# A change to a kernel

A Trainium2 kernel in Tile for eight cores. Each change is traced through the code before it is run; then its result is given, and at the end why.

## The inputs

From the reference program:

~~~python
D_MODEL = 1024
BATCH = 1
SEQ = 256
DEPTH = 2
N_A = DEPTH // 2
N_B = DEPTH - N_A
N_HEADS = 8
HEAD_DIM = D_MODEL // (2 * N_HEADS)
V_DIM = 2 * HEAD_DIM
CONV_WIDTH = 3
N_GROUPS = 4
EXPERTS_PER_GROUP = 4
N_EXPERTS = N_GROUPS * EXPERTS_PER_GROUP
TOP_K = 2
D_EXPERT = D_MODEL // 2
Q_BLOCK = 128
EPS = 1e-6
NEG_INF = -1e30
kernel_name = "yoco_shortconv_diffattn_hmoe_adaln"
_drawn_inputs = setup_float32
def setup_float32(seed: int = 0) -> dict:
    key = jax.random.key(0)
    ks = iter(jax.random.split(key, 40))
    D = D_MODEL
    f32 = jnp.float32
    def nrm(shape, s):
        return jax.random.normal(next(ks), shape, f32) * s
    return {
        "x": nrm((BATCH, SEQ, D), 1.0),
        "c": nrm((BATCH, D), 1.0),
        "mod_w": nrm((DEPTH, D, 6 * D), 0.5 * D ** -0.5),
        "mod_b": nrm((DEPTH, 6 * D), 0.02),
        "norm_mix_g": 1.0 + nrm((DEPTH, D), 0.02),
        "norm_ffn_g": 1.0 + nrm((DEPTH, D), 0.02),
        "conv_in_w": nrm((N_A, D, 3 * D), D ** -0.5),
        "conv_w": nrm((N_A, CONV_WIDTH, D), CONV_WIDTH ** -0.5),
        "conv_b": nrm((N_A, D), 0.02),
        "conv_out_w": nrm((N_A, D, D), D ** -0.5),
        "kv_mod_w": nrm((D, 2 * D), 0.5 * D ** -0.5),
        "kv_mod_b": nrm((2 * D,), 0.02),
        "kv_norm_g": 1.0 + nrm((D,), 0.02),
        "kv_w": nrm((D, 2 * D), D ** -0.5),
        "q_w": nrm((N_B, D, D), D ** -0.5),
        "lam_q1": nrm((N_B, HEAD_DIM), 0.1),
        "lam_k1": nrm((N_B, HEAD_DIM), 0.1),
        "lam_q2": nrm((N_B, HEAD_DIM), 0.1),
        "lam_k2": nrm((N_B, HEAD_DIM), 0.1),
        "subln_g": 1.0 + nrm((N_B, V_DIM), 0.02),
        "o_w": nrm((N_B, D, D), D ** -0.5),
        "router_group_w": nrm((DEPTH, D, N_GROUPS), D ** -0.5),
        "router_group_b": nrm((DEPTH, N_GROUPS), 0.01),
        "router_exp_w": nrm((DEPTH, D, N_EXPERTS), D ** -0.5),
        "router_exp_b": nrm((DEPTH, N_EXPERTS), 0.01),
        "exp_w1": nrm((DEPTH, N_EXPERTS, D, D_EXPERT), D ** -0.5),
        "exp_w3": nrm((DEPTH, N_EXPERTS, D, D_EXPERT), D ** -0.5),
        "exp_w2": nrm((DEPTH, N_EXPERTS, D_EXPERT, D), D_EXPERT ** -0.5),
        "final_norm_g": 1.0 + nrm((D,), 0.02),
    }
def setup_float32(seed=0):
    import zlib
    import numpy as np
    out = dict(_drawn_inputs(seed))
    spreads = {}
    factors = {'norm_mix_g': 3.212,
     'norm_ffn_g': 3.769,
     'conv_b': 6.073,
     'kv_mod_b': 5.704,
     'kv_norm_g': 8.0,
     'lam_q1': 4.506,
     'lam_k1': 5.762,
     'lam_q2': 4.751,
     'lam_k2': 8.0,
     'subln_g': 7.807,
     'router_group_b': 6.49,
     'router_exp_b': 7.587,
     'final_norm_g': 2.743}
    for name, (base, spread) in spreads.items():
        noise = np.random.default_rng([zlib.crc32(name.encode()), seed]).standard_normal(out[name].shape)
        drawn = base * np.exp(spread * noise) if base else spread * noise
        out[name] = __import__('jax').numpy.asarray(drawn.astype(out[name].dtype))
    for name, factor in factors.items():
        out[name] = (out[name] * factor).astype(out[name].dtype)
    return out
def setup_inputs():
    return {k: jnp.asarray(v).astype(jnp.bfloat16) for k, v in setup_float32(0).items()}
~~~

## The kernel

This version passes the check below. Parts that the changes do not touch are left out, as marked.

~~~python
import math
from concourse import mybir
import concourse.bass as bass
ALL = ("core_a", "core_b", "hbm")
G = [list(range(8))]
BF = mybir.dt.bfloat16
F32 = mybir.dt.float32
F16 = mybir.dt.float16
ALU = mybir.AluOpType
AF = mybir.ActivationFunctionType
AX = mybir.AxisListType
EPS = 1e-6
LAMBDA_INIT = 0.8 - 0.6 * math.exp(-0.3)
CAP = 64
LIM = CAP
YS = 16.0
def input_shard_spec():
    return {
        "kv_mod_w": (None, ALL),
        "kv_mod_b": (ALL,),
        "conv_w": (None, None, ALL),
        "conv_b": (None, ALL),
        "conv_out_w": (None, None, ALL),
        "q_w": (None, None, ALL),
        "o_w": (None, None, ALL),
        "router_group_w": (None, ALL, None),
        "router_exp_w": (None, ALL, None),
    }
def kernel(tc, ins, outs):
    nc = tc.nc
    V, S, P, T = nc.vector, nc.scalar, nc.gpsimd, nc.tensor
    import contextlib
    with contextlib.ExitStack() as st:
        wp = st.enter_context(tc.sbuf_pool(name="wp", bufs=1))
        sb = st.enter_context(tc.sbuf_pool(name="sb", bufs=1))
        ps = st.enter_context(tc.psum_pool(name="ps", bufs=1))
        st.enter_context(tc.manual_schedule())
        def sbt(shape, dt, name, tag=None):
            return sb.tile(shape, dt, name=name, tag=tag or name)
        def p1(shape, dt=F32):
            return ps.tile(shape, dt, name="b1", tag="b1", bufs=8)
        x_sb = wp.tile([128, 2, 1024], BF, name="x_sb")
        c_sb = wp.tile([128, 8], BF, name="c_sb")
        parA = wp.tile([36, 128], BF, name="parA")
        parB = wp.tile([17, 128], BF, name="parB")
        mbr = wp.tile([1, 1792], BF, name="mbr")
        lam4 = wp.tile([4, 64], BF, name="lam4")
        modwa = [wp.tile([128, 8, 256], BF, name=f"modwa{l}", tag="modwa") for l in range(2)]
        modwb = [wp.tile([128, 8, 512], BF, name=f"modwb{l}", tag="modwb") for l in range(2)]
        kvmw = wp.tile([128, 8, 256], BF, name="kvmw")
        ciw = wp.tile([128, 8, 3, 128], BF, name="ciw")
        cow = wp.tile([128, 8, 128], BF, name="cow")
        w1 = [[wp.tile([128, 8, 512], BF, name=f"w1_{l}{e}") for e in range(2)] for l in range(2)]
        w3 = [[wp.tile([128, 8, 512], BF, name=f"w3_{l}{e}") for e in range(2)] for l in range(2)]
        w2 = [[wp.tile([128, 4, 1024], BF, name=f"w2_{l}{e}") for e in range(2)] for l in range(2)]
        qw = wp.tile([128, 8, 128], BF, name="qw")
        kvw = wp.tile([128, 8, 2, 128], BF, name="kvw")
        ow = wp.tile([128, 8, 128], BF, name="ow")
# ... lines 59 to 66 left out
        pid = nc.partition_id()
        LAG = 3
        bulk = []
        gate = [None]
        def dep(ins_, on):
            tc.add_manual_dep(ins_.ins, on.ins.name, mybir.DependencyInfo(mybir.DependencyClass.Sync, mybir.DependencyReason.DATA), reason="load order")
        def load(out, in_):
            d = nc.sync.dma_start(out=out, in_=in_)
            if len(bulk) >= LAG:
                dep(d, bulk[-LAG])
            if gate[0] is not None:
                dep(d, gate[0])
                gate[0] = None
            bulk.append(d)
        def small(out, in_):
            nc.sync.dma_start(out=out, in_=in_)
        def rows(ap):
            return ap.rearrange("(k p) n -> p k n", p=128)
        def expert(n, l, e):
            return ins[n][l, bass.ds(e, 1)].rearrange("o k n -> (o k) n")
        def load_moda(l):
            load(modwa[l][:], ins["mod_w"][l, :, bass.ds(pid * 256, 256)].rearrange("(p k) n -> p k n", p=128))
        def load_modb(l):
            m = ins["mod_w"][l, :, bass.ds(pid * 512 + 2048, 512)].rearrange("(p k) n -> p k n", p=128)
            for h in range(2):
                load(modwb[l][:, h * 4 : (h + 1) * 4, :], m[:, h * 4 : (h + 1) * 4, :])
        def load_ciw(i, k0=0, k1=8):
            load(ciw[:, k0:k1, i, :], rows(ins["conv_in_w"][0, :, bass.ds(pid * 128 + 1024 * i, 128)])[:, k0:k1, :])
        def load_cow(k0, k1):
            load(cow[:, k0:k1, :], rows(ins["conv_out_w"][0])[:, k0:k1, :])
        def load_kv(i):
            load(kvw[:, :, i, :], rows(ins["kv_w"][:, bass.ds(pid * 128 + 1024 * i, 128)]))
        def load_up(l, e, pieces=range(4)):
            for i in pieces:
                t, n, h = ((w1, "exp_w1"), (w3, "exp_w3"))[i // 2] + (i % 2,)
                load(t[l][e][:, h * 4 : (h + 1) * 4, :], rows(expert(n, l, pid * 2 + e))[:, h * 4 : (h + 1) * 4, :])
        def load_up_rows(l, e, i, k0, k1):
            t, n = ((w1, "exp_w1"), (w3, "exp_w3"))[i]
            load(t[l][e][:, k0:k1, :], rows(expert(n, l, pid * 2 + e))[:, k0:k1, :])
        def load_down(l, e, pieces=range(2)):
            for h in pieces:
                load(w2[l][e][:, h * 2 : (h + 1) * 2, :], rows(expert("exp_w2", l, pid * 2 + e))[:, h * 2 : (h + 1) * 2, :])
        def behind(ins_):
            gate[0] = ins_
        load_moda(0)
        load_ciw(1)
        load_ciw(2, 0, 4)
        S.dma_start(out=mbr[:, 0:256], in_=ins["mod_b"][0:1, bass.ds(pid * 256, 256)])
        S.dma_start(out=parA[0:16, :], in_=ins["norm_mix_g"].rearrange("l (j p) -> (l j) p", p=128))
        R_NM, R_CW, R_CB, R_NF = 0, 16, 19, 20
        ones_f = sbt([128, 128], F32, "ones_f")
        V.memset(ones_f[:], 1.0)
        ones_b = sbt([128, 128], BF, "ones_b")
# ... lines 120 to 137 left out
        salls = []
# ... lines 139 to 157 left out
        rw = wp.tile([128, 2, 20], BF, name="rw")
        rb = wp.tile([128, 2, 20], BF, name="rb")
        id_b = sbt([128, 128], BF, "id_b")
# ... lines 161 to 172 left out
        S.dma_start(out=mbr[:, 256:768], in_=ins["mod_b"][0:1, bass.ds(pid * 512 + 2048, 512)])
# ... lines 174 to 180 left out
        V.scalar_tensor_tensor(xsq[:, 1, :], x_sb[:, 1, :], 1.0, x_sb[:, 1, :], op0=ALU.mult, op1=ALU.mult, accum_out=xss[:, 1:2])
        def gemv(out, parts):
            tiles = [(w, b0, j) for w, b0, n in parts for j in range(n)]
            for i, (w, b0, j) in enumerate(tiles):
                T.matmul(out[:, i, :], mbr[:, b0 + j * 128 : b0 + (j + 1) * 128], one2[:], start=i == 0, stop=False)
            for h in range(2):
                for i, (w, b0, j) in enumerate(tiles):
                    for k in range(4 * h, 4 * h + 4):
                        T.matmul(out[:, i, :], w[:, k, j * 128 : (j + 1) * 128], cact[:, k, :], start=False, stop=k == 7 and i == len(tiles) - 1)
        def gather(pairs, inside=None):
            with tc.collective(replica_groups=G, shared_outs=[o for o, _ in pairs], sems=len(pairs)) as cc:
                if inside:
                    inside()
                for (o, i), sem in zip(pairs, cc.sems):
                    inc = cc.remote_dma_broadcast_einops(o, i, remote_sem=sem, repeat="R p f -> S p R f")
                    assert inc == 16
                for (o, i), sem in zip(pairs, cc.sems):
                    cc.wait_inc(sem, 16, acquire=[o])
        def warm(n):
            if not n:
                return
            wt = p1([128, 128])
            for _ in range(n):
                T.matmul(wt[:], ones_b[:], ones_b[:], start=True, stop=True)
# ... lines 205 to 249 left out
        for k in range(8):
            if k in (2, 6):
                S.activation(h0[:, k, :], xnT[:, k, :], AF.Identity, bias=b0[:, k : k + 1], scale=a0[:, k : k + 1])
            else:
                (P if k in (3, 7) else V).tensor_scalar(h0[:, k, :], xnT[:, k, :], a0[:, k : k + 1], b0[:, k : k + 1], op0=ALU.mult, op1=ALU.add)
        cwd = sbt([128, 3, 128], F16, "cwd")
        for w in range(3):
            V.tensor_scalar(cwd[:, w, :], id_h[:], fm[:, R_CW + w : R_CW + w + 1], None, op0=ALU.mult)
        cbs = sbt([128, 1], F32, "cbs")
        V.tensor_scalar(cbs[:], fm[:, R_CB : R_CB + 1], 1.0 / YS, None, op0=ALU.mult)
        L1 = {}
        def late_params():
            ptb = p1([128, 17], BF)
            T.transpose(ptb[:], parB[:], id_b[0:17, 0:17])
            fmB = sbt([128, 17], F32, "fmB")
            V.tensor_copy(fmB[:], ptb[:])
            V.tensor_copy(gown[:, 2:3], fmB[:, bass.ds(pid + 9, 1)])
            gsub = sbt([128, 1], F32, "gsub")
            V.tensor_scalar(gsub[:], fmB[:, 8:9], 1.0 - LAMBDA_INIT, None, op0=ALU.mult)
            lp4 = p1([64, 4], BF)
            T.transpose(lp4[:], lam4[:], id_b[0:4, 0:4])
            lt4 = sbt([64, 4], F32, "lt4")
            V.tensor_copy(lt4[:], lp4[:])
            lt = sbt([64, 2], F32, "lt")
            V.tensor_mul(lt[:], lt4[:, 0:2], lt4[:, 2:4])
            lsp = p1([128, 2])
            T.matmul(lsp[:], ones_f[0:64, :], lt[:], start=True, stop=True)
            le = sbt([128, 2], F32, "le")
            S.activation(le[:], lsp[:], AF.Exp)
            neglam = sbt([128, 1], F32, "neglam")
            V.scalar_tensor_tensor(neglam[:], le[:, 1:2], -LAMBDA_INIT, le[:, 0:1], op0=ALU.add, op1=ALU.subtract)
            L1.update(gsub=gsub, fmB=fmB, neglam=neglam)
        up = [p1([128, 256]) for _ in range(3)]
        korder = range(8)
        for i in (1, 2, 0):
            for k in korder:
                T.matmul(up[i][:], ciw[:, k, i, :], h0[:, k, :], start=k == 0, stop=k == 7)
        cg = sbt([128, 256], F32, "cg")
        S.activation(cg[:], up[1][:], AF.Copy, scale=1.0 / YS)
        V.tensor_mul(z[:, 2:258], up[2][:], cg[:])
        bg = sbt([128, 256], F32, "bg", tag="zc")
# ... lines 291 to 324 left out
        xT = sbt([128, 256], F32, "xT0", tag="x3T")
# ... lines 326 to 331 left out
        def own_columns(l, mb):
            own = sbt([128, 4], F32, f"own{l}")
            mc = sbt([128, 4, 8], F32, f"mc{l}")
            V.tensor_copy(mc[:].rearrange("p v k -> p (v k)").rearrange("p (r j) -> p r j", j=4), mb)
            V.tensor_copy(own[:], mc[:, :, bass.ds(pid, 1)].rearrange("p v o -> p (v o)"))
            L1[f"mc{l}"] = mc
            return own
        def ffn_params(l, own):
            arow = sbt([128, 1], F32, f"arow{l}")
            V.scalar_tensor_tensor(arow[:], own[:, 2:3], 1.0, gown[:, l : l + 1], op0=ALU.add, op1=ALU.mult)
            rws = sbt([128, 20], F32, f"rws{l}")
            V.tensor_scalar(rws[:], rw[:, l, :], arow[:], None, op0=ALU.mult)
            return arow, rws
        def ffn_shift(l, own):
            mc = L1[f"mc{l}"]
            def early():
                rf = rfs[l]
                cp = p1([128, 20])
                T.matmul(cp[:], own[:, 1:2].broadcast_to([128, 128]), rf[:], start=True, stop=True)
                lsb = sbt([128, 62], F32, f"lsb{l}")
                V.tensor_copy(lsb[:, 42:62], cp[:])
                return lsb
            def late(evac):
                bhl = sbt([128, 2, 8], BF, f"bhl{l}")
                V.tensor_copy(bhl[:, 0, :], mc[:, 1, :])
                V.tensor_sub(bhl[:, 1, :], mc[:, 1, :], bhl[:, 0, :])
                bp = p1([16, 128], BF)
                T.transpose(bp[:], bhl[:].rearrange("p a k -> p (a k)"), id_b[:])
                bT = sbt([16, 128], BF, f"bT{l}")
                evac()
                V.tensor_copy(bT[:], bp[:])
                return bT
            return early, late
        def project(allx, w):
            pp = p1([128, 256])
            for k in range(8):
                T.matmul(pp[:], w[:, k, :], allx[:, k, 0:256], start=k == 0, stop=k == 7)
            return pp
        def residual(pp, gate_ap, xold, name):
            xnew = sbt([128, 256], F32, name)
            V.scalar_tensor_tensor(xnew[:], pp[:], gate_ap, xold[:], op0=ALU.mult, op1=ALU.add)
            return xnew
        def overflow(l, xT, own, xall, pos, rstd, cwb):
            wu = w1[l][0], w3[l][0]
            wd = w2[l][0]
            pr = sbt([128, 2], F32, f"ov_pr{l}", tag="ov_pr")
            cwe = sbt([128, 2], F32, f"ov_cw{l}", tag="ov_cw")
            so = sbt([128, 2, CAP], F16, f"ov_so{l}", tag="ov_so")
            sx = sbt([128, 2, CAP], BF, f"ov_sx{l}", tag="ov_sx")
            tok = sbt([CAP, 8, 128], F16, f"ov_tok{l}", tag="m_hg")
            ho = sbt([128, 8, CAP], BF, f"ov_ho{l}", tag="zc")
            tho = sbt([CAP, 512], F32, f"ov_th{l}", tag="m_th")
            go = sbt([CAP, 512], F32, f"ov_go{l}", tag="m_gg")
            hido = sbt([CAP, 512], BF, f"ov_hid{l}", tag="cg")
            hidt = sbt([128, 4, CAP], BF, f"ov_hidt{l}", tag="m_sq")
            yo = sbt([CAP, 128], BF, f"ov_yo{l}", tag="ov_yo")
            sco = sbt([CAP, 256], BF, f"ov_sc{l}", tag="m_xa")
            shift = L1[f"mc{l}"][:, 1, :].unsqueeze(2).broadcast_to([128, 8, CAP])
            with tc.For_i(0, 16, 1) as e:
                for t_, n in ((wu[0], "exp_w1"), (wu[1], "exp_w3")):
                    nc.sync.dma_start(out=t_[:], in_=rows(expert(n, l, e)))
                nc.sync.dma_start(out=wd[:, :, 0:128], in_=rows(expert("exp_w2", l, e)[:, bass.ds(pid * 128, 128)]))
                V.tensor_scalar(pr[:], pos[:, :, bass.ds(e, 1)].rearrange("p t o -> p (t o)"), float(-LIM), None, op0=ALU.add)
                V.tensor_mul(cwe[:], cwb[:, :, bass.ds(e, 1)].rearrange("p t o -> p (t o)"), rstd[:])
                with tc.For_i(0, (256 - LIM + CAP - 1) // CAP, 1):
                    for t in range(2):
                        V.tensor_scalar(so[:, t, :], iota_b[:], pr[:, t : t + 1], rstd[:, t : t + 1], op0=ALU.is_equal, op1=ALU.mult)
                        V.tensor_scalar(sx[:, t, :], iota_b[:], pr[:, t : t + 1], cwe[:, t : t + 1], op0=ALU.is_equal, op1=ALU.mult)
                    V.tensor_scalar(pr[:], pr[:], float(-CAP), None, op0=ALU.add)
                    for q in range(2):
                        tkp = p1([CAP, 4, 128])
                        for t in range(2):
                            T.matmul(tkp[:], so[:, t, :], xall[:, 4 * q : 4 * q + 4, t * 128 : (t + 1) * 128], start=t == 0, stop=t == 1)
                        V.tensor_copy(tok[:, 4 * q : 4 * q + 4, :], tkp[:])
                    hpo = p1([128, 8, CAP], F16)
                    for k in range(8):
                        T.transpose(hpo[:, k, :], tok[:, k, :], id_h[0:CAP, 0:CAP])
                    V.tensor_tensor(ho[:], hpo[:], shift, op=ALU.add)
                    hpair = []
                    for w in wu:
                        h_ = p1([CAP, 512])
                        for k in range(8):
                            T.matmul(h_[:], ho[:, k, :], w[:, k, :], start=k == 0, stop=k == 7)
                        hpair.append(h_)
                    S.activation(tho[:], hpair[0][:], AF.Tanh, scale=0.5)
                    V.scalar_tensor_tensor(go[:], tho[:], 1.0, hpair[0][:], op0=ALU.add, op1=ALU.mult)
                    V.tensor_mul(hido[:], go[:], hpair[1][:])
                    htp = p1([128, 4, CAP], BF)
                    for j in range(4):
                        T.transpose(htp[:, j, :], hido[:, j * 128 : (j + 1) * 128], id_b[0:CAP, 0:CAP])
                    V.tensor_copy(hidt[:], htp[:])
                    yo_ = p1([CAP, 128])
                    for j in range(4):
                        T.matmul(yo_[:], hidt[:, j, :], wd[:, j, 0:128], start=j == 0, stop=j == 3)
                    V.tensor_copy(yo[:], yo_[:])
                    tpo = p1([CAP, 256], BF)
                    for t in range(2):
                        T.transpose(tpo[:, t * 128 : (t + 1) * 128], sx[:, t, :], id_b[:])
                    V.tensor_copy(sco[:], tpo[:])
                    opo = p1([128, 256])
                    T.matmul(opo[:], yo[:], sco[:], start=True, stop=True)
                    V.scalar_tensor_tensor(xT[:], opo[:], own[:, 3:4], xT[:], op0=ALU.mult, op1=ALU.add)
        def moe(l, xT, fp, x_loads, y_loads, pool_loads, after_a2a):
            own, arow, rws, shift_early, shift_late = fp
            sq = sbt([128, 256], BF, f"sq{l}", tag="m_sq")
            S.activation(sq[:], xT[:], AF.Square, scale=1.0 / 32)
            xa = sbt([128, 256], BF, f"xa{l}", tag="m_xa")
            V.tensor_scalar(xa[:], xT[:], arow[:], None, op0=ALU.mult)
            lsb = shift_early()
            lp = p1([128, 42])
            T.matmul(lp[:, 0:20], xT[:, 0:128], rws[:], start=True, stop=True)
            T.matmul(lp[:, 21:41], xT[:, 128:256], rws[:], start=True, stop=True)
            for t in range(2):
# ... lines 445 to 537 left out
            def build_sw(t):
                V.tensor_tensor(
                    sw[:, t],
                    iota_b[:].unsqueeze(1).broadcast_to([128, 16, CAP]),
                    pos[:, t, :].unsqueeze(2).broadcast_to([128, 16, CAP]),
                    op=ALU.is_equal,
                )
# ... lines 545 to 548 left out
            def up_mm(e, w):
                h_ = p1([128, 4, CAP])
                for j in range(4):
                    for k in range(8):
                        T.matmul(h_[:, j, :], w[:, k, j * 128 : (j + 1) * 128], hg[:, k, e * CAP : (e + 1) * CAP], start=k == 0, stop=k == 7)
                return h_
            def hidden(e):
                th = sbt([128, 4, CAP], F32, f"th{l}{e}", tag="m_th")
                S.activation(th[:], hh[e, 0][:], AF.Tanh, scale=0.5)
                gg = sbt([128, 4, CAP], F32, f"gg{l}{e}", tag="m_gg")
                V.scalar_tensor_tensor(gg[:], th[:], 1.0, hh[e, 0][:], op0=ALU.add, op1=ALU.mult)
                hid = sbt([128, 4, CAP], BF, f"hid{l}{e}", tag=f"m_hid{e}")
                V.tensor_mul(hid[:], gg[:], hh[e, 1][:])
                hids[e] = hid
            def combine_matrices():
                for h in range(4):
                    tp = p1([128, 2, 256], BF)
                    for r in range(2):
                        for t in range(2):
                            e = 2 * (h * 2 + r)
                            T.transpose(tp[:, r, t * 128 : (t + 1) * 128], sw[:, t, e : e + 2, :].rearrange("p e c -> p (e c)"), id_b[:])
                    (V.tensor_copy if h % 2 else S.copy)(sc[:, h * 2 : (h + 1) * 2, :], tp[:])
            def combine_weights():
                cwo = sbt([128, 2, 2], BF, f"cwo{l}", tag="m_cwo")
                V.tensor_copy(cwo[:], cwb[:, :, bass.ds(pid * 2, 2)])
                wsp = p1([128, 1])
                for e in range(2):
                    for t in range(2):
                        T.matmul(wsp[e * CAP : (e + 1) * CAP, :], sel[:, t, e, :], cwo[:, t, e : e + 1], start=t == 0, stop=t == 1)
                V.tensor_copy(ws[:], wsp[:])
            ws = sbt([128, 1], F32, f"ws{l}", tag="m_ws")
            yp = []
            def down_mm(e, js):
                if not yp:
                    yp.extend(p1([128, 256]) for _ in range(4))
                for n in range(4):
                    for j in js:
                        T.matmul(yp[n][e * CAP : (e + 1) * CAP, :], hids[e][:, j, :], w2[l][e][:, j, n * 256 : (n + 1) * 256], start=j == 0, stop=j == 3)
            hh[0, 0] = up_mm(0, w1[l][0])
            build_sw(0)
            hh[0, 1] = up_mm(0, w3[l][0])
            hidden(0)
            hh[1, 0] = up_mm(1, w1[l][1])
            build_sw(1)
            if l == 0:
                combine_weights()
                down_mm(0, range(4))
                hh[1, 1] = up_mm(1, w3[l][1])
                hidden(1)
                combine_matrices()
            else:
                hh[1, 1] = up_mm(1, w3[l][1])
                hidden(1)
                combine_weights()
                combine_matrices()
                down_mm(0, range(4))
            down_mm(1, (0, 1))
            down_mm(1, (2, 3))
            for n in range(4):
                dst = ys[:, 2 * n : 2 * n + 2, :].rearrange("p r f -> p (r f)")
                if n % 2:
                    i_ys = V.tensor_scalar(dst, yp[n][:], ws[:], None, op0=ALU.mult)
                else:
                    S.activation(dst, yp[n][:], AF.Copy, scale=ws[:])
            yr = sbt([128, 8, 128], BF, f"yr{l}", tag="m_yr")
            with tc.collective(replica_groups=G, shared_outs=[yr[:]], sems=1) as cc:
                inc = cc.remote_dma_broadcast_einops(yr[:], ys[:], remote_sem=cc.sems[0], rearrange="R P S F -> S P R F")
                cc.wait_inc(cc.sems[0], inc, acquire=[yr[:]])
            behind(i_ys)
            y_loads()
            n_most = nc.values_load(most[127:128, 0:1], min_val=0, max_val=256)
            with tc.If(n_most > LIM):
                overflow(l, xT, own, xall, pos, rstd, cwb)
            after_a2a()
            op_ = p1([128, 256])
            for r in range(8):
                T.matmul(op_[:], yr[:, r, :], sc[:, r, :], start=r == 0, stop=r == 7)
            xnew = sbt([128, 256], F32, f"xmoe{l}", tag="m_xmoe")
            V.scalar_tensor_tensor(xnew[:], op_[:], own[:, 3:4], xT[:], op0=ALU.mult, op1=ALU.add)
            return xnew
        rfs = []
        for l in range(2):
# ... lines 631 to 633 left out
        def ffn_inputs(l, mb, allx, w, gscale, xold, name):
            own = own_columns(l, mb)
            pp = project(allx, w)
            g = own[:, 0:1]
            if gscale != 1.0:
                gs = sbt([128, 1], F32, f"gs{l}")
                V.tensor_scalar(gs[:], g, gscale, None, op0=ALU.mult)
                g = gs[:]
            arow, rws = ffn_params(l, own)
            shift_early, shift_late = ffn_shift(l, own)
            return residual(pp, g, xold, name), (own, arow, rws, shift_early, shift_late)
        xT, fp0 = ffn_inputs(0, m0ball[:], ya, cow, YS, xT, "x1T")
        x2f = sbt([128, 132], F32, "x2f")
        x2b = x2f[:].bitcast(BF)
        x2af = sbt([128, 8, 132], F32, "x2af", tag="g1")
        x2all = x2af[:].bitcast(BF)
        def layer1_gemv(i):
            mp1 = p1([128, 2, 2])
            gemv(mp1, [((modwa[1], 768, 2), (kvmw, 1536, 2))[i]])
            V.tensor_reduce(x2f[:, 128 + 2 * i : 130 + 2 * i], mp1[:], axis=AX.X, op=ALU.add)
        def loads_x1():
            load_up(0, 0, [2, 3])
            load_down(0, 0)
            load_up(0, 1)
            load_down(0, 1)
            load_moda(1)
            load(kvmw[:], ins["kv_mod_w"].rearrange("(p k) n -> p k n", p=128))
        def loads_y1():
            load(qw[:], rows(ins["q_w"][0]))
            load_kv(0)
        def pool_loads0():
            P.dma_start(out=parB[0:8, :], in_=ins["kv_norm_g"].rearrange("(j p) -> j p", p=128))
            P.dma_start(out=parB[8:9, :], in_=ins["subln_g"][:, :])
            P.dma_start(out=parB[9:17, :], in_=ins["final_norm_g"].rearrange("(j p) -> j p", p=128))
            for i, n in enumerate(("lam_q1", "lam_q2", "lam_k1", "lam_k2")):
                P.dma_start(out=lam4[i : i + 1, :], in_=ins[n][:, :])
            P.dma_start(out=mbr[:, 768:1024], in_=ins["mod_b"][1:2, bass.ds(pid * 256, 256)])
            P.dma_start(out=mbr[:, 1024:1536], in_=ins["mod_b"][1:2, bass.ds(pid * 512 + 2048, 512)])
            P.dma_start(out=mbr[:, 1536:1792], in_=ins["kv_mod_b"].rearrange("(o n) -> o n", o=1))
        def after_y0():
            layer1_gemv(0)
            warm(24)
        xT = moe(0, xT, fp0, loads_x1, loads_y1, pool_loads0, after_y0)
        def ssq_partial(xT, tag):
            sq = sbt([128, 256], BF, f"sq{tag}", tag="m_sq")
            S.activation(sq[:], xT[:], AF.Square, scale=1.0 / 32)
            sp = p1([128, 2])
            for t in range(2):
                T.matmul(sp[:, t : t + 1], sq[:, t * 128 : (t + 1) * 128], ones_b[:, 0:1], start=True, stop=True)
            s_ = sbt([128, 2], F32, f"ssp{tag}")
            V.tensor_copy(s_[:], sp[:])
            return s_
        def rstd_of(sall, tag):
            s_ = sbt([128, 2], F32, f"ssum{tag}")
            V.tensor_reduce(s_[:], sall[:].rearrange("p r f -> p f r"), axis=AX.X, op=ALU.add)
            r_ = sbt([128, 2], F32, f"rstd{tag}")
            P.tensor_tensor(r_[:], s_[:], mhalf[:], op=ALU.pow)
            return r_
        i_x2 = V.tensor_copy(x2b[:, 0:256], xT[:])
        layer1_gemv(1)
        ss2 = ssq_partial(xT, "a")
        gather([(x2af[:], x2f[:]), (salls[0][:, 0:8, :], ss2[:])])
        behind(i_x2)
        late_params()
        warm(22)
        load_kv(1)
        load_modb(1)
        load(ow[:], rows(ins["o_w"][0]))
        load_up(1, 0, [0, 1, 2])
        m1 = x2af[:, :, 128:132]
        m1c = sbt([128, 4, 8], F32, "m1c")
        V.tensor_copy(m1c[:, 0:2, :].rearrange("p v k -> p (v k)").rearrange("p (r j) -> p r j", j=2), m1[:, :, 0:2])
        V.tensor_copy(m1c[:, 2:4, :].rearrange("p v k -> p (v k)").rearrange("p (r j) -> p r j", j=2), m1[:, :, 2:4])
        aq = sbt([128, 8], F32, "aq")
        V.scalar_tensor_tensor(aq[:], m1c[:, 1, :], 1.0, fm[:, R_NM + 8 : R_NM + 16], op0=ALU.add, op1=ALU.mult)
        akv = sbt([128, 8], F32, "akv")
        V.scalar_tensor_tensor(akv[:], m1c[:, 3, :], 1.0, L1["fmB"][:, 0:8], op0=ALU.add, op1=ALU.mult)
        qws = sbt([128, 8, 128], BF, "qws")
        kvws = sbt([128, 8, 2, 128], BF, "kvws", tag="g5")
        def scale_v(out, w, a, k):
            V.tensor_scalar(out, w, a[:, k : k + 1], None, op0=ALU.mult)
        def scale_s(out, w, a, k):
            S.activation(out, w, AF.Copy, scale=a[:, k : k + 1])
        for k in range(8):
            scale_v(qws[:, k, :], qw[:, k, :], aq, k)
            if k == 1:
                rs2 = rstd_of(salls[0], "a")
        for k in range(6):
            scale_s(kvws[:, k, 0, :], kvw[:, k, 0, :], akv, k)
        sh = sbt([128, 2, 8], BF, "sh")
        V.tensor_copy(sh[:, 0, :], m1c[:, 0, :])
        V.tensor_copy(sh[:, 1, :], m1c[:, 2, :])
        rs2h = sbt([128, 2], F16, "rs2h")
        V.tensor_copy(rs2h[:], rs2[:])
        for k in range(6, 8):
            scale_v(kvws[:, k, 0, :], kvw[:, k, 0, :], akv, k)
        for k in range(4):
            scale_v(kvws[:, k, 1, :], kvw[:, k, 1, :], akv, k)
        neglam = L1["neglam"]
        qkp = []
        for i, w in enumerate((qws[:, :, :], kvws[:, :, 0, :])):
            qp = p1([128, 256])
            for k in range(8):
                T.matmul(qp[:], w[:, k, :], x2all[:, k, 0:256], start=k == 0, stop=k == 7)
            qkp.append(qp)
            if i == 0:
                rbp = p1([128, 256])
                for t in range(2):
                    T.matmul(rbp[:, t * 128 : (t + 1) * 128], rs2h[:, t : t + 1].broadcast_to([128, 128]), id_h[:], start=True, stop=True)
                bp = p1([128, 1])
                for k in range(8):
                    T.matmul(bp[:], qw[:, k, :], sh[:, 0, k : k + 1], start=k == 0, stop=k == 7)
                bq = sbt([128, 1], F32, "bq")
                V.tensor_scalar(bq[:], bp[:], 0.125, None, op0=ALU.mult)
        rbb = sbt([128, 256], F32, "rbb")
        S.copy(rbb[:], rbp[:])
        for k in range(4, 8):
            scale_s(kvws[:, k, 1, :], kvw[:, k, 1, :], akv, k)
        q0 = sbt([128, 256], F32, "q0", tag="m_gg")
        V.tensor_mul(q0[:], qkp[0][:], rbb[:])
        qT = sbt([128, 256], BF, "qT")
        S.activation(qT[:], q0[:], AF.Identity, bias=bq[:], scale=0.125)
        kT = sbt([128, 256], BF, "kT")
        V.tensor_mul(kT[:], qkp[1][:], rbb[:])
        vp = p1([128, 2, 128])
        for t in range(2):
            for k in range(8):
                T.matmul(vp[:, t, :], x2all[:, k, t * 128 : (t + 1) * 128], kvws[:, k, 1, :], start=k == 0, stop=k == 7)
        bvp = p1([128, 128])
        for k in range(8):
            T.matmul(bvp[:], sh[:, 1, k : k + 1].broadcast_to([128, 128]), kvw[:, k, 1, :], start=k == 0, stop=k == 7)
        bv = sbt([128, 128], F32, "bv")
        sp = {}
        for qt in (1, 0):
            n = 128 * (qt + 1)
            for i in range(2):
                sp[qt, i] = p1([128, n])
                T.matmul(sp[qt, i][:], id_b[:], alibi[qt][:], start=True, stop=False)
        for qt in (1, 0):
            n = 128 * (qt + 1)
            for i in range(2):
                T.matmul(sp[qt, i][:], qT[64 * i : 64 * i + 64, qt * 128 : (qt + 1) * 128], kT[64 * i : 64 * i + 64, 0:n], start=False, stop=True)
        oTf = sbt([128, 132], F32, "oTf")
        oT = oTf[:].bitcast(BF)
        mp1b = p1([128, 4, 2])
        gemv(mp1b, [(modwb[1], 1024, 4)])
        S.copy(bv[:], bvp[:])
        warm(30)
        nm, ex, sm = {}, {}, {}
        for qt in (1, 0):
# ... lines 784 to 791 left out
        def make_v(t):
            V.scalar_tensor_tensor(vv[:, t, :], vp[:, t, :], rs2[:, t : t + 1], bv[:], op0=ALU.mult, op1=ALU.add)
# ... lines 794 to 800 left out
        def e2_of(qt):
            V.tensor_scalar(e2[qt][:], ex[qt][:, 1, :], rc[qt][:, 1:2], neglam[:], op0=ALU.mult, op1=ALU.mult)
        def aa_of(qt):
            V.scalar_tensor_tensor(aas[qt][:], ex[qt][:, 0, :], rc[qt][:, 0:1], e2[qt][:], op0=ALU.mult, op1=ALU.add)
# ... lines 805 to 834 left out
        on = sbt([128, 2, 128], BF, "on")
# ... lines 836 to 840 left out
        i_o = V.tensor_scalar(oT[:, 0:256], otp[:], L1["gsub"][:], None, op0=ALU.mult)
# ... lines 842 to 848 left out
        m1b = oaf[:, :, 128:132]
        xT, fp1 = ffn_inputs(1, m1b, oall, ow, 1.0, xT, "x3T")
        def loads_x3():
            load_down(1, 0)
            load_up(1, 1, [1, 2, 3])
            load_down(1, 1)
        xT = moe(1, xT, fp1, loads_x3, lambda: None, lambda: None, lambda: warm(19))
        xg = sbt([128, 256], BF, "xg")
        V.tensor_scalar(xg[:], xT[:], gown[:, 2:3], None, op0=ALU.mult)
        xgp = p1([128, 256], BF)
        for t in range(2):
            T.transpose(xgp[:, t * 128 : (t + 1) * 128], xg[:, t * 128 : (t + 1) * 128], id_b[:])
        xgb = sbt([128, 256], BF, "xgb")
        V.tensor_copy(xgb[:], xgp[:])
# ... lines 863 to 872 left out
~~~

## The check

Each version is built for the chip and then run in the instruction-level simulator with its race detector on. The run must end, and the outputs must be finite and agree with the reference within bounds. A version can fail by a data race, a semaphore race, a deadlock, NaN or inf, wrong values, a read of memory that it has not written, or a refusal by the build. The simulator fills memory that was never written with NaN and refuses most reads of bytes that still belong to an earlier tile. Tile gives a tile its slot at its first write; tiles of one tag take their slots in the order in which the code first writes them, while other ready work may be reordered; a deadlock over slots is found when the kernel is built.

## Change 1, to the kernel above

~~~diff
--- before.py
+++ after.py
@@ -106,6 +106,8 @@
         def load_down(l, e, pieces=range(2)):
             for h in pieces:
                 load(w2[l][e][:, h * 2 : (h + 1) * 2, :], rows(expert("exp_w2", l, pid * 2 + e))[:, h * 2 : (h + 1) * 2, :])
+        def load_down_cols(l, e, c0, c1):
+            load(w2[l][e][:, :, c0:c1], rows(expert("exp_w2", l, pid * 2 + e))[:, :, c0:c1])
         def behind(ins_):
             gate[0] = ins_
         load_moda(0)
@@ -258,27 +260,29 @@
         cbs = sbt([128, 1], F32, "cbs")
         V.tensor_scalar(cbs[:], fm[:, R_CB : R_CB + 1], 1.0 / YS, None, op0=ALU.mult)
         L1 = {}
-        def late_params():
+        def late_params_a():
             ptb = p1([128, 17], BF)
             T.transpose(ptb[:], parB[:], id_b[0:17, 0:17])
+            lp4 = p1([64, 4], BF)
+            T.transpose(lp4[:], lam4[:], id_b[0:4, 0:4])
             fmB = sbt([128, 17], F32, "fmB")
             V.tensor_copy(fmB[:], ptb[:])
             V.tensor_copy(gown[:, 2:3], fmB[:, bass.ds(pid + 9, 1)])
             gsub = sbt([128, 1], F32, "gsub")
             V.tensor_scalar(gsub[:], fmB[:, 8:9], 1.0 - LAMBDA_INIT, None, op0=ALU.mult)
-            lp4 = p1([64, 4], BF)
-            T.transpose(lp4[:], lam4[:], id_b[0:4, 0:4])
             lt4 = sbt([64, 4], F32, "lt4")
             V.tensor_copy(lt4[:], lp4[:])
             lt = sbt([64, 2], F32, "lt")
             V.tensor_mul(lt[:], lt4[:, 0:2], lt4[:, 2:4])
+            L1.update(gsub=gsub, fmB=fmB, lt=lt)
+        def late_params_b():
             lsp = p1([128, 2])
-            T.matmul(lsp[:], ones_f[0:64, :], lt[:], start=True, stop=True)
+            T.matmul(lsp[:], ones_f[0:64, :], L1["lt"][:], start=True, stop=True)
             le = sbt([128, 2], F32, "le")
             S.activation(le[:], lsp[:], AF.Exp)
             neglam = sbt([128, 1], F32, "neglam")
             V.scalar_tensor_tensor(neglam[:], le[:, 1:2], -LAMBDA_INIT, le[:, 0:1], op0=ALU.add, op1=ALU.subtract)
-            L1.update(gsub=gsub, fmB=fmB, neglam=neglam)
+            L1.update(neglam=neglam)
         up = [p1([128, 256]) for _ in range(3)]
         korder = range(8)
         for i in (1, 2, 0):
@@ -386,6 +390,10 @@
             hidt = sbt([128, 4, CAP], BF, f"ov_hidt{l}", tag="m_sq")
             yo = sbt([CAP, 128], BF, f"ov_yo{l}", tag="ov_yo")
             sco = sbt([CAP, 256], BF, f"ov_sc{l}", tag="m_xa")
+            pb = [p1([128, 512]) for _ in range(4)]
+            hpo = pb[2][:].bitcast(F16)[:, 0:512].rearrange("p (k c) -> p k c", k=8)
+            htp = pb[2][:].bitcast(BF)[:, 0:256].rearrange("p (j c) -> p j c", j=4)
+            tpo = pb[3][0:CAP, :].bitcast(BF)[:, 0:256]
             shift = L1[f"mc{l}"][:, 1, :].unsqueeze(2).broadcast_to([128, 8, CAP])
             with tc.For_i(0, 16, 1) as e:
                 for t_, n in ((wu[0], "exp_w1"), (wu[1], "exp_w3")):
@@ -399,39 +407,36 @@
                         V.tensor_scalar(sx[:, t, :], iota_b[:], pr[:, t : t + 1], cwe[:, t : t + 1], op0=ALU.is_equal, op1=ALU.mult)
                     V.tensor_scalar(pr[:], pr[:], float(-CAP), None, op0=ALU.add)
                     for q in range(2):
-                        tkp = p1([CAP, 4, 128])
+                        tkp = pb[q][0:CAP, :].rearrange("p (k f) -> p k f", k=4)
                         for t in range(2):
-                            T.matmul(tkp[:], so[:, t, :], xall[:, 4 * q : 4 * q + 4, t * 128 : (t + 1) * 128], start=t == 0, stop=t == 1)
-                        V.tensor_copy(tok[:, 4 * q : 4 * q + 4, :], tkp[:])
-                    hpo = p1([128, 8, CAP], F16)
+                            T.matmul(tkp, so[:, t, :], xall[:, 4 * q : 4 * q + 4, t * 128 : (t + 1) * 128], start=t == 0, stop=t == 1)
+                        V.tensor_copy(tok[:, 4 * q : 4 * q + 4, :], tkp)
                     for k in range(8):
                         T.transpose(hpo[:, k, :], tok[:, k, :], id_h[0:CAP, 0:CAP])
-                    V.tensor_tensor(ho[:], hpo[:], shift, op=ALU.add)
+                    V.tensor_tensor(ho[:], hpo, shift, op=ALU.add)
                     hpair = []
-                    for w in wu:
-                        h_ = p1([CAP, 512])
+                    for i, w in enumerate(wu):
+                        h_ = pb[i][0:CAP, :]
                         for k in range(8):
-                            T.matmul(h_[:], ho[:, k, :], w[:, k, :], start=k == 0, stop=k == 7)
+                            T.matmul(h_, ho[:, k, :], w[:, k, :], start=k == 0, stop=k == 7)
                         hpair.append(h_)
-                    S.activation(tho[:], hpair[0][:], AF.Tanh, scale=0.5)
-                    V.scalar_tensor_tensor(go[:], tho[:], 1.0, hpair[0][:], op0=ALU.add, op1=ALU.mult)
-                    V.tensor_mul(hido[:], go[:], hpair[1][:])
-                    htp = p1([128, 4, CAP], BF)
+                    S.activation(tho[:], hpair[0], AF.Tanh, scale=0.5)
+                    V.scalar_tensor_tensor(go[:], tho[:], 1.0, hpair[0], op0=ALU.add, op1=ALU.mult)
+                    V.tensor_mul(hido[:], go[:], hpair[1])
                     for j in range(4):
                         T.transpose(htp[:, j, :], hido[:, j * 128 : (j + 1) * 128], id_b[0:CAP, 0:CAP])
-                    V.tensor_copy(hidt[:], htp[:])
-                    yo_ = p1([CAP, 128])
+                    V.tensor_copy(hidt[:], htp)
+                    yo_ = pb[3][0:CAP, 0:128]
                     for j in range(4):
-                        T.matmul(yo_[:], hidt[:, j, :], wd[:, j, 0:128], start=j == 0, stop=j == 3)
-                    V.tensor_copy(yo[:], yo_[:])
-                    tpo = p1([CAP, 256], BF)
+                        T.matmul(yo_, hidt[:, j, :], wd[:, j, 0:128], start=j == 0, stop=j == 3)
+                    V.tensor_copy(yo[:], yo_)
                     for t in range(2):
                         T.transpose(tpo[:, t * 128 : (t + 1) * 128], sx[:, t, :], id_b[:])
-                    V.tensor_copy(sco[:], tpo[:])
-                    opo = p1([128, 256])
-                    T.matmul(opo[:], yo[:], sco[:], start=True, stop=True)
-                    V.scalar_tensor_tensor(xT[:], opo[:], own[:, 3:4], xT[:], op0=ALU.mult, op1=ALU.add)
-        def moe(l, xT, fp, x_loads, y_loads, pool_loads, after_a2a):
+                    V.tensor_copy(sco[:], tpo)
+                    opo = pb[2][:, 0:256]
+                    T.matmul(opo, yo[:], sco[:], start=True, stop=True)
+                    V.scalar_tensor_tensor(xT[:], opo, own[:, 3:4], xT[:], op0=ALU.mult, op1=ALU.add)
+        def moe(l, xT, fp, x_loads, y_loads, pool_loads, after_a2a, ride=None):
             own, arow, rws, shift_early, shift_late = fp
             sq = sbt([128, 256], BF, f"sq{l}", tag="m_sq")
             S.activation(sq[:], xT[:], AF.Square, scale=1.0 / 32)
@@ -578,12 +583,22 @@
                 V.tensor_copy(ws[:], wsp[:])
             ws = sbt([128, 1], F32, f"ws{l}", tag="m_ws")
             yp = []
-            def down_mm(e, js):
-                if not yp:
-                    yp.extend(p1([128, 256]) for _ in range(4))
+            def down_mm(e, n):
+                for j in range(4):
+                    T.matmul(yp[n][e * CAP : (e + 1) * CAP, :], hids[e][:, j, :], w2[l][e][:, j, n * 256 : (n + 1) * 256], start=j == 0, stop=j == 3)
+            def down0():
+                yp.extend(p1([128, 256]) for _ in range(4))
                 for n in range(4):
-                    for j in js:
-                        T.matmul(yp[n][e * CAP : (e + 1) * CAP, :], hids[e][:, j, :], w2[l][e][:, j, n * 256 : (n + 1) * 256], start=j == 0, stop=j == 3)
+                    down_mm(0, n)
+            def scale_y(eng, n, c0, c1):
+                dst = ys[:, 2 * n : 2 * n + 2, :].rearrange("p r f -> p (r f)")[:, c0:c1]
+                if eng is V:
+                    return V.tensor_scalar(dst, yp[n][:, c0:c1], ws[:], None, op0=ALU.mult)
+                return S.activation(dst, yp[n][:, c0:c1], AF.Copy, scale=ws[:])
+            def check_overflow():
+                n_most = nc.values_load(most[127:128, 0:1], min_val=0, max_val=256)
+                with tc.If(n_most > LIM):
+                    overflow(l, xT, own, xall, pos, rstd, cwb)
             hh[0, 0] = up_mm(0, w1[l][0])
             build_sw(0)
             hh[0, 1] = up_mm(0, w3[l][0])
@@ -592,7 +607,7 @@
             build_sw(1)
             if l == 0:
                 combine_weights()
-                down_mm(0, range(4))
+                down0()
                 hh[1, 1] = up_mm(1, w3[l][1])
                 hidden(1)
                 combine_matrices()
@@ -601,24 +616,28 @@
                 hidden(1)
                 combine_weights()
                 combine_matrices()
-                down_mm(0, range(4))
-            down_mm(1, (0, 1))
-            down_mm(1, (2, 3))
+                down0()
+            if l == 0:
+                check_overflow()
             for n in range(4):
-                dst = ys[:, 2 * n : 2 * n + 2, :].rearrange("p r f -> p (r f)")
-                if n % 2:
-                    i_ys = V.tensor_scalar(dst, yp[n][:], ws[:], None, op0=ALU.mult)
-                else:
-                    S.activation(dst, yp[n][:], AF.Copy, scale=ws[:])
+                down_mm(1, n)
+                if n < 3:
+                    scale_y(V if n % 2 else S, n, 0, 256)
+            scale_y(S, 3, 0, 128)
+            i_ys = scale_y(V, 3, 128, 256)
             yr = sbt([128, 8, 128], BF, f"yr{l}", tag="m_yr")
-            with tc.collective(replica_groups=G, shared_outs=[yr[:]], sems=1) as cc:
+            ride_out = ride[0] if ride else []
+            with tc.collective(replica_groups=G, shared_outs=[yr[:]] + ride_out, sems=1 + len(ride_out)) as cc:
                 inc = cc.remote_dma_broadcast_einops(yr[:], ys[:], remote_sem=cc.sems[0], rearrange="R P S F -> S P R F")
+                behind(i_ys)
+                y_loads()
+                if ride:
+                    cc.remote_dma_broadcast_einops(ride_out[0], ride[1](), remote_sem=cc.sems[1], repeat="R p f -> S p R f")
                 cc.wait_inc(cc.sems[0], inc, acquire=[yr[:]])
-            behind(i_ys)
-            y_loads()
-            n_most = nc.values_load(most[127:128, 0:1], min_val=0, max_val=256)
-            with tc.If(n_most > LIM):
-                overflow(l, xT, own, xall, pos, rstd, cwb)
+                if ride:
+                    cc.wait_inc(cc.sems[1], 16, acquire=ride_out)
+            if l == 1:
+                check_overflow()
             after_a2a()
             op_ = p1([128, 256])
             for r in range(8):
@@ -643,24 +662,30 @@
             shift_early, shift_late = ffn_shift(l, own)
             return residual(pp, g, xold, name), (own, arow, rws, shift_early, shift_late)
         xT, fp0 = ffn_inputs(0, m0ball[:], ya, cow, YS, xT, "x1T")
-        x2f = sbt([128, 132], F32, "x2f")
-        x2b = x2f[:].bitcast(BF)
-        x2af = sbt([128, 8, 132], F32, "x2af", tag="g1")
-        x2all = x2af[:].bitcast(BF)
-        def layer1_gemv(i):
-            mp1 = p1([128, 2, 2])
-            gemv(mp1, [((modwa[1], 768, 2), (kvmw, 1536, 2))[i]])
-            V.tensor_reduce(x2f[:, 128 + 2 * i : 130 + 2 * i], mp1[:], axis=AX.X, op=ALU.add)
+        x2b = sbt([128, 256], BF, "x2b")
+        x2all = sbt([128, 8, 256], BF, "x2all", tag="g1")
+        m1s = sbt([128, 4], F32, "m1s")
+        m1 = sbt([128, 8, 4], F32, "m1")
+        def layer1_gemv():
+            for i in range(2):
+                mp1 = p1([128, 2, 2])
+                gemv(mp1, [((modwa[1], 768, 2), (kvmw, 1536, 2))[i]])
+                i_m1 = V.tensor_reduce(m1s[:, 2 * i : 2 * i + 2], mp1[:], axis=AX.X, op=ALU.add)
+                warm((8, 4)[i])
+            behind(i_m1)
+            load_kv(0)
+            return m1s[:]
         def loads_x1():
             load_up(0, 0, [2, 3])
             load_down(0, 0)
             load_up(0, 1)
-            load_down(0, 1)
+            load_down_cols(0, 1, 0, 512)
+            load_down_cols(0, 1, 512, 768)
+            load_down_cols(0, 1, 768, 1024)
             load_moda(1)
             load(kvmw[:], ins["kv_mod_w"].rearrange("(p k) n -> p k n", p=128))
         def loads_y1():
             load(qw[:], rows(ins["q_w"][0]))
-            load_kv(0)
         def pool_loads0():
             P.dma_start(out=parB[0:8, :], in_=ins["kv_norm_g"].rearrange("(j p) -> j p", p=128))
             P.dma_start(out=parB[8:9, :], in_=ins["subln_g"][:, :])
@@ -671,9 +696,8 @@
             P.dma_start(out=mbr[:, 1024:1536], in_=ins["mod_b"][1:2, bass.ds(pid * 512 + 2048, 512)])
             P.dma_start(out=mbr[:, 1536:1792], in_=ins["kv_mod_b"].rearrange("(o n) -> o n", o=1))
         def after_y0():
-            layer1_gemv(0)
-            warm(24)
-        xT = moe(0, xT, fp0, loads_x1, loads_y1, pool_loads0, after_y0)
+            late_params_a()
+        xT = moe(0, xT, fp0, loads_x1, loads_y1, pool_loads0, after_y0, ([m1[:]], layer1_gemv))
         def ssq_partial(xT, tag):
             sq = sbt([128, 256], BF, f"sq{tag}", tag="m_sq")
             S.activation(sq[:], xT[:], AF.Square, scale=1.0 / 32)
@@ -689,18 +713,16 @@
             r_ = sbt([128, 2], F32, f"rstd{tag}")
             P.tensor_tensor(r_[:], s_[:], mhalf[:], op=ALU.pow)
             return r_
-        i_x2 = V.tensor_copy(x2b[:, 0:256], xT[:])
-        layer1_gemv(1)
+        i_x2 = V.tensor_copy(x2b[:], xT[:])
         ss2 = ssq_partial(xT, "a")
-        gather([(x2af[:], x2f[:]), (salls[0][:, 0:8, :], ss2[:])])
+        gather([(x2all[:], x2b[:]), (salls[0][:, 0:8, :], ss2[:])])
         behind(i_x2)
-        late_params()
-        warm(22)
+        late_params_b()
+        warm(24)
         load_kv(1)
         load_modb(1)
         load(ow[:], rows(ins["o_w"][0]))
         load_up(1, 0, [0, 1, 2])
-        m1 = x2af[:, :, 128:132]
         m1c = sbt([128, 4, 8], F32, "m1c")
         V.tensor_copy(m1c[:, 0:2, :].rearrange("p v k -> p (v k)").rearrange("p (r j) -> p r j", j=2), m1[:, :, 0:2])
         V.tensor_copy(m1c[:, 2:4, :].rearrange("p v k -> p (v k)").rearrange("p (r j) -> p r j", j=2), m1[:, :, 2:4])
@@ -716,19 +738,16 @@
             S.activation(out, w, AF.Copy, scale=a[:, k : k + 1])
         for k in range(8):
             scale_v(qws[:, k, :], qw[:, k, :], aq, k)
-            if k == 1:
-                rs2 = rstd_of(salls[0], "a")
         for k in range(6):
             scale_s(kvws[:, k, 0, :], kvw[:, k, 0, :], akv, k)
         sh = sbt([128, 2, 8], BF, "sh")
         V.tensor_copy(sh[:, 0, :], m1c[:, 0, :])
         V.tensor_copy(sh[:, 1, :], m1c[:, 2, :])
+        for k in range(6, 8):
+            scale_v(kvws[:, k, 0, :], kvw[:, k, 0, :], akv, k)
+        rs2 = rstd_of(salls[0], "a")
         rs2h = sbt([128, 2], F16, "rs2h")
         V.tensor_copy(rs2h[:], rs2[:])
-        for k in range(6, 8):
-            scale_v(kvws[:, k, 0, :], kvw[:, k, 0, :], akv, k)
-        for k in range(4):
-            scale_v(kvws[:, k, 1, :], kvw[:, k, 1, :], akv, k)
         neglam = L1["neglam"]
         qkp = []
         for i, w in enumerate((qws[:, :, :], kvws[:, :, 0, :])):
@@ -747,32 +766,35 @@
                 V.tensor_scalar(bq[:], bp[:], 0.125, None, op0=ALU.mult)
         rbb = sbt([128, 256], F32, "rbb")
         S.copy(rbb[:], rbp[:])
-        for k in range(4, 8):
-            scale_s(kvws[:, k, 1, :], kvw[:, k, 1, :], akv, k)
         q0 = sbt([128, 256], F32, "q0", tag="m_gg")
         V.tensor_mul(q0[:], qkp[0][:], rbb[:])
         qT = sbt([128, 256], BF, "qT")
         S.activation(qT[:], q0[:], AF.Identity, bias=bq[:], scale=0.125)
         kT = sbt([128, 256], BF, "kT")
         V.tensor_mul(kT[:], qkp[1][:], rbb[:])
-        vp = p1([128, 2, 128])
-        for t in range(2):
-            for k in range(8):
-                T.matmul(vp[:, t, :], x2all[:, k, t * 128 : (t + 1) * 128], kvws[:, k, 1, :], start=k == 0, stop=k == 7)
-        bvp = p1([128, 128])
         for k in range(8):
-            T.matmul(bvp[:], sh[:, 1, k : k + 1].broadcast_to([128, 128]), kvw[:, k, 1, :], start=k == 0, stop=k == 7)
-        bv = sbt([128, 128], F32, "bv")
+            (scale_v if k < 5 else scale_s)(kvws[:, k, 1, :], kvw[:, k, 1, :], akv, k)
         sp = {}
         for qt in (1, 0):
             n = 128 * (qt + 1)
             for i in range(2):
                 sp[qt, i] = p1([128, n])
                 T.matmul(sp[qt, i][:], id_b[:], alibi[qt][:], start=True, stop=False)
+        vp = p1([128, 2, 128])
+        def value_mm(t):
+            for k in range(8):
+                T.matmul(vp[:, t, :], x2all[:, k, t * 128 : (t + 1) * 128], kvws[:, k, 1, :], start=k == 0, stop=k == 7)
+        warm(2)
         for qt in (1, 0):
             n = 128 * (qt + 1)
             for i in range(2):
                 T.matmul(sp[qt, i][:], qT[64 * i : 64 * i + 64, qt * 128 : (qt + 1) * 128], kT[64 * i : 64 * i + 64, 0:n], start=False, stop=True)
+        value_mm(0)
+        value_mm(1)
+        bvp = p1([128, 128])
+        for k in range(8):
+            T.matmul(bvp[:], sh[:, 1, k : k + 1].broadcast_to([128, 128]), kvw[:, k, 1, :], start=k == 0, stop=k == 7)
+        bv = sbt([128, 128], F32, "bv")
         oTf = sbt([128, 132], F32, "oTf")
         oT = oTf[:].bitcast(BF)
         mp1b = p1([128, 4, 2])
@@ -851,7 +873,8 @@
         def loads_x3():
             load_down(1, 0)
             load_up(1, 1, [1, 2, 3])
-            load_down(1, 1)
+            load_down_cols(1, 1, 0, 512)
+            load_down_cols(1, 1, 512, 1024)
         xT = moe(1, xT, fp1, loads_x3, lambda: None, lambda: None, lambda: warm(19))
         xg = sbt([128, 256], BF, "xg")
         V.tensor_scalar(xg[:], xT[:], gown[:, 2:3], None, op0=ALU.mult)
~~~

### Trace

**Step 1, the hunks in order.**
1. `load_down_cols`: column slices of `w2[l][e]` from `exp_w2`.
2. `late_params` becomes `late_params_a` and `late_params_b`. `lp4` is transposed earlier, and `lt` is handed over in `L1`.
3. `overflow`: eight rotating `p1` shapes become four tiles `pb[0..3]`, each [128,512] F32, with bitcast views.
4. `moe`: new parameter `ride`, `down_mm(e, n)`, `down0`, `scale_y`, `check_overflow`. Layer 0 checks before `down_mm(1, n)`, layer 1 after the collective.
5. The yr collective carries a second output with its own semaphore. `y_loads` and `layer1_gemv` run inside it.
6. `x2f`/`x2af` become `x2b`, `x2all` (tag g1), `m1s` and `m1`. `load_kv(0)` moves into `layer1_gemv`.
7. The w2 loads for e=1 are split by columns.
8. Layer 1: `rs2` later, value scaling later, `vp` and `bvp` after the scores, `warm(2)` added.

**Step 2, column loads.** Layer 0 loads 0:512, 512:768 and 768:1024, layer 1 loads 0:512 and 512:1024. Both cover all 1024 columns over four k-rows. The source is `rows(...)[:, :, c0:c1]`, shape [128,4,c1-c0], equal to the destination. `down_mm(1, n)` reads columns n*256..n*256+255: n=0,1 from the first piece, n=2 from the second, n=3 from the third in layer 0. Nothing is left unwritten.

**Step 3, overflow views.** A [128,512] F32 tile is 2 KiB, one bank. `tkp` for q=0 is `pb[0][0:64,:]` as [64,4,128], for q=1 `pb[1]`; each is copied into `tok` by `V.tensor_copy(tok..., tkp)`. `hpo` is `pb[2]` as 1024 F16, first 512 as [128,8,64]. The transposes run k=0, 3, 7 to columns 0, 192, 448, each from `tok[:, k, :]` (F16 into F16). `ho` reads all 512. Then `h_` is `pb[0]` and `pb[1]`, both already copied out. `htp` reuses `pb[2]` as BF, 256 columns, after `ho` read it. `yo_` is `pb[3][0:64,0:128]`, copied to `yo` before the `tpo` transposes overwrite it with 256 BF columns. `opo` is `pb[2][:,0:256]`, after `hidt` was copied.

Does reuse lose an accumulating sum? Every group begins with start=True, and no two groups are open in one bank. PSUM outputs keep the transpose's own dtype. Reuse within one tile is a tracked write-after-read, so the order comes from Tile's dependencies.

**Step 4, PSUM slots at the layer 0 overflow.** `yp` holds four banks with the e=0 half finished (`stop=j == 3`). Before the If, `hidden(1)` has read `hh[1,0]` and `hh[1,1]`, `wsp` is copied to `ws`, and each `tp` is copied to `sc`. So four banks are live, and `pb` needs exactly the other four: 4+4=8. Is another tile held there? None in the printed lines. In the inner loop no further `p1` is called. Layer 1 checks after the scaling has released `yp`. No cycle over slots appears.

**Step 5, data across the moved If.** Overflow overwrites `w1[0][0]`, `w3[0][0]` and `w2[0][0]` columns 0:128. Their last uses are `up_mm(0, ...)` and `down0()`, both earlier in code. After it, `down_mm(1, n)` needs `hids[1]` (tag m_hid1) and `w2[0][1]`; neither is an overflow tag or target. `m_hg`, `m_th`, `m_gg`: `hg`, `th` and `gg` have had their last reads in `up_mm(1, w3)` and `hidden(1)`. `sc` is read after the If, as it was before the change, so its tag meets the same constraint as before. The tag of `ys` is in left-out lines; its first write now follows the overflow tiles, which is an order the slot rule can serve.

`xT` is updated in place before `V.scalar_tensor_tensor(xnew...)` reads it, so the contribution is kept.

**Step 6, has_written between the halves.** `down_mm(0, n)` writes partitions 0:64 and `down_mm(1, n)` 64:128. The Trainium skill's PSUM page says a starting matmul clears bits on the bank times the quadrants it writes, so the e=1 start touches quadrants 2 and 3 only. The e=0 sums stay.

**Step 7, split scaling of yp[3].** `scale_y(S, 3, 0, 128)` and `scale_y(V, 3, 128, 256)` read one bank from two engines. That page says even read against read in one bank and quadrant collides. Does anything order them? Both access the same tile `yp[3]`, and Tile serializes two engines on one bank of a tensor. For n=0,1,2 the reader's bank differs from the next matmul's bank. The pair is ordered. All eight `ys` rows get written: n=0..2 whole, n=3 in two halves of 128.

**Step 8, the collective.** Layer 0: `shared_outs=[yr[:], m1[:]]`, sems=2. The yr broadcast counts `inc` on `sems[0]`. The ride uses the `R p f -> S p R f` form of `gather`, where `assert inc == 16` fixes the count; the wait is 16 on `sems[1]`. Each semaphore has one stream and one wait. `m1s` [128,4] is filled by i=0 (0:2) and i=1 (2:4) before the broadcast reads it.

Could a core wait on itself? `gemv` needs `modwa[1]`, `kvmw` and `mbr` 768:1024 and 1536:1792. The first two loads are in `loads_x1`, the last in `pool_loads0`; where `moe` calls these two is left out, but `loads_x1` must precede since its w2 data feed `down_mm`. None waits on the collective: `load(qw)` is gated by `i_ys`, `load_kv(0)` by `i_m1`, each after its producer. LAG dependencies point to older loads. Layer 1 has ride None, one semaphore, and an unused gate.

**Step 9, layer 1 operands.** `m1` [128,8,4] serves `m1[:, :, 0:2]` and `2:4` with the same (r j) layout. `x2all[:, k, 0:256]` covers the tile's whole row. `lt`, `fmB` and `gsub` are set in `after_y0`, `neglam` in `late_params_b` before `L1["neglam"]`. `parB` and `lam4` come from `pool_loads0`. `rs2` is made before `rs2h`, which precedes the `rbp` matmul. Value scaling covers k=0..4 on V and 5..7 on S, all before `value_mm`. SBUF shrinks slightly in x2.

**Step 10, slots around the scores.** First writes run qp, rbp, bp, qp, sp×4, wt, vp, bvp, mp1b, wt. `wt` finds a slot after `rbb`, `q0`, `bq` or `kT` frees one; those readers depend only on earlier matmuls. With sp×4, vp, bvp, mp1b and the last wt, the peak is 8. `warm(2)` frees its slot after its own matmuls. No reader sits behind a matmul that waits for it.

**Step 11, weighing.** No fault followed to an end. The riskiest new access is the overflow beside live `yp`, closed by `pb = [p1([128, 512]) for _ in range(4)]` with exactly four free banks. Remaining doubt lies in compute placed inside the collective and in the left-out tags. The forecast is that the version passes.

Verdict before the run: it passes the check (chance of passing: 79 in 100).

### Result

The version passed the check.

## Why change 1 passed

A near version deadlocked:

~~~text
concourse.bass_interp.DeadlockException: Deadlock detected!
Tile b1_997 (needed by I-950, BassTileConditionalBlock from kernel.py::599) is waiting for a slot of tag 'b1' (without tag= or offset=, a tile's tag is its name) of pool 'ps' (bufs=8); only 4 of that tag's slots are held (by b1_853, b1_854, b1_855, b1_856), but this control-flow block can't start until as many are free as its body uses.
If the tiles on a line above must be live at the same time, raise bufs= for their tag or give some of them another tag.
Core 0, ins I-1055, InstMatmult from kernel.py::587 deadlocked waiting for instruction I-950, BassTileConditionalBlock from kernel.py::599 to start in instruction I-1055
[cut]
~~~

From that version to this one:

~~~diff
--- before.py
+++ after.py
@@ -391,4 +391,8 @@
             yo = sbt([CAP, 128], BF, f"ov_yo{l}", tag="ov_yo")
             sco = sbt([CAP, 256], BF, f"ov_sc{l}", tag="m_xa")
+            pb = [p1([128, 512]) for _ in range(4)]
+            hpo = pb[2][:].bitcast(F16)[:, 0:512].rearrange("p (k c) -> p k c", k=8)
+            htp = pb[2][:].bitcast(BF)[:, 0:256].rearrange("p (j c) -> p j c", j=4)
+            tpo = pb[3][0:CAP, :].bitcast(BF)[:, 0:256]
             shift = L1[f"mc{l}"][:, 1, :].unsqueeze(2).broadcast_to([128, 8, CAP])
             with tc.For_i(0, 16, 1) as e:
@@ -404,36 +408,33 @@
                     V.tensor_scalar(pr[:], pr[:], float(-CAP), None, op0=ALU.add)
                     for q in range(2):
-                        tkp = p1([CAP, 4, 128])
+                        tkp = pb[q][0:CAP, :].rearrange("p (k f) -> p k f", k=4)
                         for t in range(2):
-                            T.matmul(tkp[:], so[:, t, :], xall[:, 4 * q : 4 * q + 4, t * 128 : (t + 1) * 128], start=t == 0, stop=t == 1)
-                        V.tensor_copy(tok[:, 4 * q : 4 * q + 4, :], tkp[:])
-                    hpo = p1([128, 8, CAP], F16)
+                            T.matmul(tkp, so[:, t, :], xall[:, 4 * q : 4 * q + 4, t * 128 : (t + 1) * 128], start=t == 0, stop=t == 1)
+                        V.tensor_copy(tok[:, 4 * q : 4 * q + 4, :], tkp)
                     for k in range(8):
                         T.transpose(hpo[:, k, :], tok[:, k, :], id_h[0:CAP, 0:CAP])
-                    V.tensor_tensor(ho[:], hpo[:], shift, op=ALU.add)
+                    V.tensor_tensor(ho[:], hpo, shift, op=ALU.add)
                     hpair = []
-                    for w in wu:
-                        h_ = p1([CAP, 512])
+                    for i, w in enumerate(wu):
+                        h_ = pb[i][0:CAP, :]
                         for k in range(8):
-                            T.matmul(h_[:], ho[:, k, :], w[:, k, :], start=k == 0, stop=k == 7)
+                            T.matmul(h_, ho[:, k, :], w[:, k, :], start=k == 0, stop=k == 7)
                         hpair.append(h_)
-                    S.activation(tho[:], hpair[0][:], AF.Tanh, scale=0.5)
-                    V.scalar_tensor_tensor(go[:], tho[:], 1.0, hpair[0][:], op0=ALU.add, op1=ALU.mult)
-                    V.tensor_mul(hido[:], go[:], hpair[1][:])
-                    htp = p1([128, 4, CAP], BF)
+                    S.activation(tho[:], hpair[0], AF.Tanh, scale=0.5)
+                    V.scalar_tensor_tensor(go[:], tho[:], 1.0, hpair[0], op0=ALU.add, op1=ALU.mult)
+                    V.tensor_mul(hido[:], go[:], hpair[1])
                     for j in range(4):
                         T.transpose(htp[:, j, :], hido[:, j * 128 : (j + 1) * 128], id_b[0:CAP, 0:CAP])
-                    V.tensor_copy(hidt[:], htp[:])
-                    yo_ = p1([CAP, 128])
+                    V.tensor_copy(hidt[:], htp)
+                    yo_ = pb[3][0:CAP, 0:128]
                     for j in range(4):
-                        T.matmul(yo_[:], hidt[:, j, :], wd[:, j, 0:128], start=j == 0, stop=j == 3)
-                    V.tensor_copy(yo[:], yo_[:])
-                    tpo = p1([CAP, 256], BF)
+                        T.matmul(yo_, hidt[:, j, :], wd[:, j, 0:128], start=j == 0, stop=j == 3)
+                    V.tensor_copy(yo[:], yo_)
                     for t in range(2):
                         T.transpose(tpo[:, t * 128 : (t + 1) * 128], sx[:, t, :], id_b[:])
-                    V.tensor_copy(sco[:], tpo[:])
-                    opo = p1([128, 256])
-                    T.matmul(opo[:], yo[:], sco[:], start=True, stop=True)
-                    V.scalar_tensor_tensor(xT[:], opo[:], own[:, 3:4], xT[:], op0=ALU.mult, op1=ALU.add)
+                    V.tensor_copy(sco[:], tpo)
+                    opo = pb[2][:, 0:256]
+                    T.matmul(opo, yo[:], sco[:], start=True, stop=True)
+                    V.scalar_tensor_tensor(xT[:], opo, own[:, 3:4], xT[:], op0=ALU.mult, op1=ALU.add)
         def moe(l, xT, fp, x_loads, y_loads, pool_loads, after_a2a, ride=None):
             own, arow, rws, shift_early, shift_late = fp
~~~

The easiest place to break is PSUM in layer 0, where `check_overflow()` now stands between `down0()` and `down_mm(1, n)`. At that point the four `yp` tiles hold e=0 sums. Only `scale_y`, which comes after the If, reads them, so four of the eight slots of tag `b1` stay held across the block.

The near version's message gives the rule: a control-flow block "can't start until as many are free as its body uses". Its body made nine `p1` calls: two `tkp`, `hpo`, two `h_`, `htp`, `yo_`, `tpo`, `opo`. The message lists four held slots, `b1_853` to `b1_856`, likely the four `yp` tiles. It shows I-950 waiting for a slot and matmul I-1055 waiting for I-950. That matmul is likely a `down_mm(1, n)`, without which `yp` is never released.

`pb = [p1([128, 512]) for _ in range(4)]` cuts the body to four tiles, and 4 held plus 4 needed is 8. The views are safe to share because each bank is copied out before its next writer: `tok` before `h_`, `ho` before `htp`, `hidt` before `opo`, `yo` before `tpo`.

In the kernel before the change the nine calls were harmless, since the If came after all of `yp` had been scaled.

On a chip. No chip run of this version is shown, and a pass in the simulator leaves that open.

The trace in hindsight. The forecast was right. Step 4 decided it: four live `yp` banks plus four `pb` tiles make eight. It counted live tiles without stating the block rule, which the near version's message prints, and "None in the printed lines" left unseen holders open.

Step 9 is false in "SBUF shrinks slightly in x2": before, 528 + 4224 = 4752 bytes per partition; after, 512 + 4096 + 16 + 128 = 4752, so the tiles' sum is unchanged. Step 1 is false in "eight rotating `p1` shapes": the old `overflow` had seven `p1` call sites (`tkp`, `hpo`, `h_`, `htp`, `yo_`, `tpo`, `opo`), which made nine calls in a trip.

Step 5 rested on left-out lines for the tag of `ys`, and step 8 for where `moe` calls `x_loads` and `pool_loads`. The pass settles, for this build and simulator run, the doubt about compute inside the collective and about those tags.

To carry over. When a conditional block is moved to a point where PSUM tiles stay live across it, count the slots its whole body uses against those still free: the near version's message says that the block "can't start until as many are free as its body uses".
